# A change to a kernel

A Trainium2 kernel in raw Bass. Each change is traced through the code before it is run; then its result is given, and at the end why.

## The inputs

From the reference program:

~~~python
D_MODEL = 1024
BATCH = 1
SEQ = 256
DEPTH = 2
CTX_LEN = 256
GRID_W = 64
GLA_HEADS = 4
GLA_DK = 64
GLA_DV = 128
GLA_KW = GLA_HEADS * GLA_DK
GLA_VW = GLA_HEADS * GLA_DV
DECAY_RANK = 16
GATE_NORMALIZER = 16.0
CHUNK = 64
CONV_CH = D_MODEL - GLA_VW
CONV_K = 3
MIX_W = GLA_VW + CONV_CH
PROJ_SIZES = (GLA_KW, GLA_KW, GLA_VW, GLA_VW, DECAY_RANK, DECAY_RANK, CONV_CH, CONV_CH, CONV_CH)
PROJ_W = sum(PROJ_SIZES)
D_FF = 2816
N_EXPERTS = 8
TOP_K = 2
D_FF_EXPERT = 3584
N_DENSE = (DEPTH + 1) // 2
N_MOE = DEPTH // 2
EPS = 1e-6
kernel_name = "hybrid_gla_shortconv_moe_dit"
_drawn_inputs = setup_inputs
def setup_inputs(seed: int = 0) -> dict:
    key = jax.random.key(seed)
    ks = iter(jax.random.split(key, 32))
    nrm = lambda shape, scale: jax.random.normal(next(ks), shape, jnp.float32) * scale
    gain = lambda shape: 1.0 + nrm(shape, 0.02)
    d = D_MODEL
    return {
        "x": nrm((BATCH, SEQ, d), 1.0),
        "c": nrm((BATCH, d), 1.0),
        "ctx": nrm((BATCH, CTX_LEN, d), 1.0),
        "c_ctx": nrm((d,), 1.0),
        "w_mod": nrm((DEPTH, d, 6 * d), d ** -0.5),
        "b_mod": nrm((DEPTH, 6 * d), 0.02),
        "g_mix_pre": gain((DEPTH, d)),
        "g_mix_post": gain((DEPTH, d)),
        "w_in": nrm((DEPTH, d, PROJ_W), d ** -0.5),
        "w_decay": nrm((DEPTH, 2, DECAY_RANK, GLA_KW), DECAY_RANK ** -0.5),
        "b_decay": nrm((DEPTH, 2, GLA_KW), 0.5),
        "gla_norm": gain((DEPTH, GLA_DV)),
        "conv_w": nrm((DEPTH, CONV_K, CONV_CH), CONV_K ** -0.5),
        "w_out": nrm((DEPTH, MIX_W, d), MIX_W ** -0.5),
        "g_ffn_pre": gain((DEPTH, d)),
        "g_ffn_post": gain((DEPTH, d)),
        "w1": nrm((N_DENSE, d, D_FF), d ** -0.5),
        "w3": nrm((N_DENSE, d, D_FF), d ** -0.5),
        "w2": nrm((N_DENSE, D_FF, d), D_FF ** -0.5),
        "w_router": nrm((N_MOE, d, N_EXPERTS), d ** -0.5),
        "e_w1": nrm((N_MOE, N_EXPERTS, d, D_FF_EXPERT), d ** -0.5),
        "e_w3": nrm((N_MOE, N_EXPERTS, d, D_FF_EXPERT), d ** -0.5),
        "e_w2": nrm((N_MOE, N_EXPERTS, D_FF_EXPERT, d), D_FF_EXPERT ** -0.5),
    }
def setup_inputs(seed=0):
    import zlib
    import numpy as np
    out = dict(_drawn_inputs(seed))
    spreads = {}
    factors = {'gla_norm': 4.047}
    for name, (base, spread) in spreads.items():
        noise = np.random.default_rng([zlib.crc32(name.encode()), seed]).standard_normal(out[name].shape)
        drawn = base * np.exp(spread * noise) if base else spread * noise
        out[name] = __import__('jax').numpy.asarray(drawn.astype(out[name].dtype))
    for name, factor in factors.items():
        out[name] = (out[name] * factor).astype(out[name].dtype)
    return out
~~~

## The kernel

This version passes the check below. Parts that the changes do not touch are left out, as marked.

~~~python
from contextlib import ExitStack
import numpy as np
import concourse.bass as bass
from concourse import mybir
F32 = mybir.dt.float32
BF16 = mybir.dt.bfloat16
F32R = mybir.dt.float32r
I32 = mybir.dt.int32
U8 = mybir.dt.uint8
ALU = mybir.AluOpType
ACT = mybir.ActivationFunctionType
SILU = "silu_and_others"
LOG_AND_EXP = "natural_log_exp_and_others"
AX_X = mybir.AxisListType.X
P = 128
D = 1024
KD = D // P
CTX, SEQ = 256, 256
TOK = CTX + SEQ
TT = SEQ // P
DEPTH = 2
HEADS, DK, DV = 4, 64, 128
# ... lines 23 to 30 left out
JF = DFF // P
NE = 8
DFE = 3584
# ... lines 34 to 47 left out
RINGW = ROWS_AT + 1024
UNITS = 2 * JF
PAIRS = KD // 2
IN_UNITS = []
# ... lines 52 to 57 left out
BLK = 512
NB = DFE // BLK
PIECES = 6
PIECE = 4 * BLK
# ... lines 62 to 75 stand in the diff
STEPS = 2 * NB
# ... lines 77 to 88 stand in the diff
    eng.br_cond(chosen < FEW + 1, f"{tag}_few_in0", f"{tag}_wide_in0")
# ... lines 90 to 97 left out
        narrow_next = mid(e)
# ... lines 99 to 164 left out
    turn = [0]
# ... lines 166 to 190 left out
        blocks = range(4) if L == 0 else range(2, 4)
# ... lines 192 to 262 left out
def hybrid_backbone(nc, x, c, ctx_in, c_ctx, w_mod, b_mod, g_mix_pre, g_mix_post, w_in, w_decay, b_decay, gla_norm,
# ... lines 264 to 268 left out
    for n, (name, bank, chunks) in enumerate(uses):
# ... lines 270 to 281 left out
    for half in range(2):
# ... lines 283 to 293 left out
    with ExitStack() as stack:
        def sb(name, shape, dt=F32):
            return stack.enter_context(nc.sbuf_tensor(name, shape, dt))
        def sem(name):
            return stack.enter_context(nc.semaphore(name))
# ... lines 299 to 302 left out
        ring, ring_r = sb_twice("ring", [P, RINGW])
# ... lines 304 to 306 left out
        with nc.sbuf_tensor("below_rounded", [P, JF * TOK], F32):
            with nc.sbuf_tensor("work_rounded", [P, WORK - JF * TOK], F32R) as work_r:
# ... lines 309 to 312 left out
        ident = sb("ident", [P, P])
# ... lines 314 to 329 left out
        ps = [stack.enter_context(nc.psum_tensor(f"ps{i}", [P, 512], F32)) for i in range(8)]
# ... lines 331 to 362 left out
        xsel = part(2048, KD, P)
        xsel_high = part(0, KD, P, of=work_r)
        xsel_low = part(1024, KD, P, of=work_r)
        xsel2 = part(JF * TOK + 1024, KD, P)
# ... lines 367 to 374 left out
        esg = part(10240, 2, BLK)
        slotno = part(6144, 256)
        before = part(6400, P)
        tie = part(6528, NE * NE)
        rank_words = part(6592, 2, TT, NE * NE)
        last_place = WORK - PIECE
        spare_words = mixT[:, :, :].rearrange("p a b -> p (a b)")
# ... lines 382 to 389 stand in the diff
        highs = [x_low[:, 0:4, :].rearrange("p a b -> p (a b)"), x_low[:, 4:8, :].rearrange("p a b -> p (a b)"),
# ... lines 391 to 453 left out
        piece_in = [sem(f"piece_in{i}") for i in range(ESLOTS)]
        piece_free = [sem(f"piece_free{i}") for i in range(ESLOTS)]
        high_ready = sem("high_ready")
        high_used = sem("high_used")
        low_ready = sem("low_ready")
# ... lines 459 to 464 left out
        xsel_low_ready = sem("xsel_low_ready")
        swt_ready = sem("swt_ready")
        swt_done = sem("swt_done")
        extra_ready = sem("extra_ready")
        extra_done = sem("extra_done")
        gu_ready = sem("gu_ready")
        egate_ready = sem("egate_ready")
        esg_ready = sem("esg_ready")
        hid_ready = sem("hid_ready")
        turn_ready = sem("turn_ready")
        eh_ready = sem("eh_ready")
# ... lines 476 to 479 left out
        sum_done = sem("sum_done")
# ... lines 481 to 495 left out
        for name, tiles in sums:
# ... lines 497 to 556 left out
        def piece_words(e, key, of=ring):
            s = piece(e, key)[0]
            if s == ESLOTS - 2:
                return (rounded_words if of is ring_r else spare_words)[:, 0:PIECE]
# ... lines 561 to 566 stand in the diff
        free_count = [0] * ESLOTS
        freed_by = {}
        for e_ in range(NE):
# ... lines 570 to 578 stand in the diff
                else:
                    free_count[s_] += 1
                    freed_by[e_, key_] = (piece_free[s_], free_count[s_])
        def frees(ins, e, key):
            if freed_by[e, key][0] is piece_free[piece(e, key)[0]]:
                ins.then_inc(piece_free[piece(e, key)[0]], 1)
# ... lines 585 to 595 stand in the diff
            return w[0, expert, r0:r0 + tiles * P, a:a + n].rearrange("e (k p) n -> p (e k) n", p=P)
# ... lines 597 to 603 left out
        def _(sp):
# ... lines 605 to 644 left out
            for e in range(NE):
# ... lines 646 to 649 left out
                for key in ORDER:
                    s, turn_ = piece(e, key)
                    if turn_ == 0 and s < 2 * SLOTS:
                        sp.wait_ge(tile_ready, chunk_last[last_chunk[s // 2]] + 1)
                    elif turn_ == 0:
                        wait_tile(sp, ("mcol", 1, 11) if s == ESLOTS - 3 else ("y", 1, KD - 1))
                    else:
# ... lines 657 to 668 stand in the diff
                        sp.dma_start(dst, src).then_inc(piece_in[s], 16)
            for i in range(4):
                wait_drained(sp, ("out", i))
# ... lines 672 to 687 left out
        def _(pe):
# ... lines 689 to 1058 left out
            def last_gather(e):
                if e + 1 < NE:
# ... lines 1061 to 1141 stand in the diff
                add_slots(e, lambda s, half: yslot[H * half:H * half + H, 0:512],
                          lambda s, half: swt_up[H:2 * H, :] if half else swt[0:H, e % 2, :], 1)
                last_gather(e)
            def mid(e):
# ... lines 1146 to 1152 stand in the diff
                    for part_ in parts:
                        pe.wait_ge(high_ready, n + 1)
                        for q in part_:
                            cols = slice(q * BLK, (q + 1) * BLK)
                            pe.matmul(outs[q], high[q], w_high_[:, cols], start=q < first, stop=False,
                                      skip_group_check=True)
                            ins = pe.matmul(outs[q], low[q], w_high_[:, cols], start=False, stop=False,
                                            skip_group_check=True)
                        if part_ is parts[-1]:
                            ins.then_inc(high_used, 1)
# ... lines 1163 to 1196 stand in the diff
                    pe.wait_ge(eh_ready, e * STEPS + 2 * b + 2)
                    pe.wait_ge(eh_low_ready, e * STEPS + 2 * b + 2)
                    for i in range(2):
                        js = [2 * i + q // 2 for q in range(4)]
                        ins = piece_product(("dn", b, i), [ps[q % 2][:] for q in range(4)],
                                            [eh_high[:, b % 2, j * P:(j + 1) * P] for j in js],
                                            [eh_low[:, b % 2, j * P:(j + 1) * P] for j in js],
                                            2 if b == 0 and i == 0 else 0, 2 if b == NB - 1 and i == 1 else 0,
                                            ((0, 2), (1, 3)) if b == NB - 1 and i == 1 else (range(4),))
                    return ins
# ... lines 1207 to 1232 stand in the diff
                add_slots(e, lambda s, half: yslot[:, half * 512:(half + 1) * 512],
                          lambda s, half: swt[:, e % 2, :], 1, FAR_SUMS)
                if e == NE - 1:
                    pe.wait_ge(sum_done, 4 * NE)
            def big(e):
# ... lines 1238 to 1250 left out
                pe.wait_ge(swt_done, e + 1)
                for t in range(TT):
# ... lines 1253 to 1262 stand in the diff
                                key = ("dn", b, i)
                                wait_piece(pe, e, key)
                                for jj in range(2):
                                    j = 2 * i + jj
                                    for half in range(2):
                                        o = jj * D + half * BLK
                                        ins = pe.matmul(ps[half][:], big_eh[:, 2 * t + b % 2, j * P:(j + 1) * P],
                                                        piece_words(e, key)[:, o:o + BLK],
                                                        start=(j == 0), stop=(j == 3), skip_group_check=True)
# ... lines 1272 to 1310 stand in the diff
                pe.wait_ge(y_vector, STEPS * (e + 1))
# ... lines 1312 to 1330 left out
        def _(act):
# ... lines 1332 to 1484 left out
                wait_tile(act, ("P", L, len(LEVELS), 3))
# ... lines 1486 to 1553 left out
                wait_tile(act, ("gate", i))
# ... lines 1555 to 1562 left out
            def take_gather(e, to):
                act.wait_ge(gather_ready, 2 * e + 2)
                act.copy(to[:, 4:8, :], ps[5][:].rearrange("p (m t) -> p m t", m=4)).then_inc(xsel_scalar, 1)
            def few(e):
# ... lines 1567 to 1583 stand in the diff
            def mid(e):
                narrow_next = act.mark_branch_hint_location()
                def split(n):
                    if n < PER:
                        at_ = e * PER + n
                        wait_piece(act, e, ORDER[n])
# ... lines 1590 to 1601 stand in the diff
                    act.wait_ge(turn_ready, e * STEPS + 2 * b + 2)
                    act.copy(eh_high[:, b % 2, :], ps[6 + b % 2][:]).then_inc(eh_ready, 2)
                for n in range(PER + 2):
                    if n == 2:
# ... lines 1606 to 1634 stand in the diff
            def rest():
                for n, (t, half) in enumerate(SUMS):
                    i = 2 * t + half
                    act.wait_ge(sum_done, 4 * (NE - 1) + n + 1)
# ... lines 1639 to 1647 left out
        def _(dve):
# ... lines 1649 to 1684 left out
            def low_part(dst, src, high):
                return dve.tensor_tensor(dst, src, high, ALU.subtract)
# ... lines 1687 to 1878 left out
                        wait_tile(dve, ("P", L, s - 1, 3))
# ... lines 1880 to 1942 left out
                wait_tile(dve, ("P", L, len(LEVELS) - 1, 3))
# ... lines 1944 to 2117 left out
            def select(e):
                if e >= 2:
                    dve.wait_ge(sum_done, 4 * (e - 1))
                for t in range(TT):
                    one_hot = (small[:, 2:4, :] if e else place)[:, t, e:e + 1]
                    part_of = (small[:, 4:6, :] if e else share)[:, t, e:e + 1]
                    dve.tensor_scalar(selg[:, e % 2, t, :], slotno, one_hot, None,
                                      ALU.is_equal).then_inc(sel_ready, 1)
                    dve.tensor_scalar(selw[:, e % 2, t, :], slotno, one_hot, part_of,
                                      ALU.is_equal, ALU.mult).then_inc(sel_ready, 1)
            def arrange():
                R = NE - 1
# ... lines 2130 to 2182 left out
            def few(e):
                H = FEW
                dve.sem_inc(extra_done, 3)
                dve.sem_inc(low_ready, PER)
                dve.sem_inc(eh_low_ready, STEPS)
# ... lines 2188 to 2202 stand in the diff
                    take_weights(e + 1)
            def few_end(e):
                H = FEW
# ... lines 2206 to 2208 left out
            def mid(e):
                narrow_next = dve.mark_branch_hint_location()
                dve.sem_inc(extra_done, 3)
                def split(n):
# ... lines 2213 to 2227 stand in the diff
                             eh_high[:, b % 2, :].bitcast(F32)).then_inc(eh_low_ready, 2)
                for n in range(PER + 2):
                    if n == 2:
                        dve.wait_ge(xsel_scalar, e + 1)
                        low_part(xsel_low[:, 4:8, :], ps[5][:].rearrange("p (m t) -> p m t", m=4),
# ... lines 2233 to 2246 stand in the diff
                dve.wait_ge(y_ready, STEPS * (e + 1))
                dve.tensor_copy(yslot[:, 512:1024], ps[1][:]).then_inc(y_vector, STEPS)
                add_slots(e, FAR_SUMS)
                return narrow_next
            def big(e):
# ... lines 2252 to 2254 left out
                for half in range(2):
                    dve.wait_ge(extra_ready, 3 * e + half + 1)
                    dve.tensor_copy(xsel2[:, 4 * half:4 * half + 4, :],
# ... lines 2258 to 2265 stand in the diff
                                dve.wait_ge(y_vector, e * STEPS + 2 * (b - 1) + t + 1)
                            for half in range(2):
                                y = (yslot2 if t else yslot)[:, half * 512:(half + 1) * 512]
                                if b == 0:
                                    ins = dve.tensor_copy(y, ps[half][:])
                                else:
                                    ins = dve.tensor_tensor(y, y, ps[half][:], ALU.add)
# ... lines 2273 to 2292 stand in the diff
                add_slots(e)
# ... lines 2294 to 2336 left out
~~~

## The check

Each version is built for the chip and then run in the instruction-level simulator with its race detector on. The run must end, and the outputs must be finite and agree with the reference within bounds. A version can fail by a data race, a semaphore race, a deadlock, NaN or inf, wrong values, a read of memory that it has not written, or a refusal by the build. The simulator fills memory that was never written with NaN and refuses most reads of bytes that still belong to an earlier tile. The race detector takes semaphore waits and drains, with what follows from them, as order. Queue order serves between TensorE's matmuls and transposes, except in the row-tile case below; on another engine it does not order a compute instruction's write after an earlier compute instruction's read, whatever the distance. It also counts as data races, when nothing orders them, two engines on one PSUM bank and 32-partition quadrant, reads included; two matmuls from different row tiles of one tiling mode into one bank and quadrant; and two Pool instructions in which different Q7 cores both read or both write the same 16 partitions, the cores being counted from each operand's start partition. A wait on an engine's compute instruction covers its earlier compute instructions. Most reads of SBUF or PSUM bytes last written under another tensor's name are refused, padding included.

## Change 1, to the kernel above

~~~diff
--- before.py
+++ after.py
@@ -62,14 +62,17 @@
 ESLOTS = RINGW // PIECE + 2
 WORK = 15360
 FEW = 64
-SPANS = [[b for b in (2 * s, 2 * s + 1) if b < NB] for s in range((NB + 1) // 2)]
+SPANS = [[0, 1, 2, 3], [4, 5, 6]]
 NS = len(SPANS)
-ROUNDS = [2 * KD // (4 // len(blocks)) for blocks in SPANS]
 def gate_up(s):
-    return [("gu", s, i) for i in range(ROUNDS[s])]
-def downs(s):
-    return [("dn", b, i) for b in SPANS[s] for i in range(2)]
-ORDER = sum([gate_up(s) + (downs(s - 1) if s else []) for s in range(NS)], []) + downs(NS - 1)
+    return [(w, s, k) for w in "gu" for k in range(KD)]
+def gates(s):
+    return gate_up(s)[:KD]
+def ups(s):
+    return gate_up(s)[KD:]
+def downs(*blocks):
+    return [("dn", b, i) for b in blocks for i in range(2)]
+ORDER = gates(0) + ups(0) + gates(1) + downs(0, 1) + ups(1) + downs(2, 3, 4, 5, 6)
 PLACE = {piece: n for n, piece in enumerate(ORDER)}
 PER = len(ORDER)
 HIGHS = 3
@@ -77,12 +80,12 @@
 SUMS = [(t, half) for half in range(2) for t in range(2)]
 NEAR_SUMS, FAR_SUMS = (2, 3, 6, 7), (0, 1, 6, 7)
 def big_step(b, t):
-    blocks = SPANS[b // 2]
-    return 4 * (b // 2) + t * len(blocks) + b % 2
-gates_end = [("gu", s, ROUNDS[s] - 2) for s in range(NS)]
-ups_end = [("gu", s, ROUNDS[s] - 1) for s in range(NS)]
-turns_at = {("gu", s, ROUNDS[s] // 2 - 1): SPANS[s - 1] for s in range(1, NS)}
-turns_at["dn", NB - 3, 1] = SPANS[NS - 1]
+    s = 0 if b in SPANS[0] else 1
+    return 2 * SPANS[s][0] + t * len(SPANS[s]) + b - SPANS[s][0]
+gates_at = {("g", 0, KD - 1): (0, 1), ("u", 0, 0): (2, 3), ("g", 1, KD - 1): (4, 5), ("u", 1, KD // 2): (6,)}
+hidden_at = {("u", 0, KD - 1): (0, 1), ("g", 1, 0): (2, 3), ("u", 1, KD - 1): (4, 5), ("dn", 2, 0): (6,)}
+turns_at = {("g", 1, KD // 2 - 1): (0, 1), ("u", 1, KD // 2 - 1): (2, 3), ("dn", 2, 1): (4,), ("dn", 3, 1): (5,),
+            ("dn", 4, 1): (6,)}
 def lay_out(nc, eng, tag, count_of, few_head, few, few_end, mid, mid_end, big, rest):
     root = nc.cur_bb
     chosen = count_of(eng, 0)
@@ -382,8 +385,13 @@
         hid = sq
         eh = spare_words[:, PIECE:PIECE + 2 * BLK].rearrange("p (a n) -> p a n", a=2)
         big_words = hT[:, :, :].rearrange("p a b -> p (a b)")
-        big_hid = big_words[:, 0:4 * BLK].rearrange("p (a n) -> p a n", a=4)
-        big_eh = big_words[:, 4 * BLK:8 * BLK].rearrange("p (a n) -> p a n", a=4)
+        big_eh = spare_words[:, PIECE:PIECE + 4 * BLK].rearrange("p (a n) -> p a n", a=4)
+        def hidden_words(b):
+            return esg[:, b % 4, :] if b % 4 < 2 else hid[:, b % 4 - 2, :]
+        def big_hidden(b, t):
+            if b == NB - 1:
+                return esg[:, t, :]
+            return big_words[:, (4 * t + b % 4) * BLK:(4 * t + b % 4 + 1) * BLK]
         rounded_words = x_high[:, :, :].rearrange("p a b -> p (a b)")
         eh_high = rounded_words[:, PIECE:PIECE + 2 * BLK].rearrange("p (a n) -> p a n", a=2)
         eh_low = rounded_words[:, PIECE + 2 * BLK:PIECE + 4 * BLK].rearrange("p (a n) -> p a n", a=2)
@@ -561,6 +569,8 @@
             if s == ESLOTS - 1:
                 return work_r[:, last_place - JF * TOK:] if of is ring_r else work[:, last_place:]
             return of[:, s * PIECE:(s + 1) * PIECE]
+        def piece_width(key):
+            return PIECE if key[0] == "dn" else BLK * len(SPANS[key[1]])
         def wait_piece(eng, e, key):
             s, turn_ = piece(e, key)
             eng.wait_ge(piece_in[s], 16 * (turn_ + 1))
@@ -570,9 +580,9 @@
             for key_ in ORDER:
                 s_ = piece(e_, key_)[0]
                 kind_, n_, i_ = key_
-                if kind_ == "gu" and i_ == ROUNDS[n_] - 2:
+                if kind_ == "g" and i_ == KD - 1:
                     freed_by[e_, key_] = (egate_ready, e_ * STEPS + 2 * SPANS[n_][-1] + 2)
-                elif kind_ == "gu" and i_ == ROUNDS[n_] - 1:
+                elif kind_ == "u" and i_ == KD - 1:
                     freed_by[e_, key_] = (gu_ready, e_ * STEPS + 2 * SPANS[n_][-1] + 2)
                 elif key_ == ("dn", NB - 1, 1):
                     freed_by[e_, key_] = (y_ready, STEPS * (e_ + 1))
@@ -585,11 +595,13 @@
         def wait_free(eng, at_):
             eng.wait_ge(*freed_by[at_ // PER, ORDER[at_ % PER]])
         def gate_bank(b):
-            return ps[2 + b % 2]
+            return ps[(2, 3, 6, 4, 2, 3, 4)[b]]
         def up_bank(b):
-            return ps[3] if len(SPANS[b // 2]) == 1 else ps[6 + b] if b < 2 else ps[4 + b % 2]
-        def narrow_bank(b):
-            return ps[(4 if b // 2 == 1 else 2) + b % 2]
+            return ps[(7, 5, 0, 1, 5, 2, 3)[b]]
+        def narrow_bank(w, b):
+            return ps[(2 if w == "g" else 4) + b // 2 % 2]
+        def narrow_turn_bank(b):
+            return ps[7 if b == 2 else 6]
         def rows(w, a, n):
             return w[:, a:a + n].rearrange("(k p) n -> p k n", p=P)
         def expert_rows(w, expert, r0, tiles, a, n):
@@ -657,12 +669,11 @@
                         wait_free(sp, e * PER + PLACE[key] - ESLOTS)
                     dst = piece_words(e, key)
                     kind, n, i = key
-                    if kind == "gu":
-                        tiles = 4 // len(SPANS[n])
-                        width = PIECE // tiles
-                        w = e_w3 if i % 2 else e_w1
-                        src = expert_rows(w, expert, (i // 2) * tiles * P, tiles, 2 * BLK * n, width)
-                        sp.dma_start(dst.rearrange("p (k n) -> p k n", k=tiles), src).then_inc(piece_in[s], 16)
+                    if kind in "gu":
+                        width = BLK * len(SPANS[n])
+                        w = e_w3 if kind == "u" else e_w1
+                        src = expert_rows(w, expert, i * P, 1, BLK * SPANS[n][0], width)
+                        sp.dma_start(dst[:, 0:width].rearrange("p (k n) -> p k n", k=1), src).then_inc(piece_in[s], 16)
                     else:
                         r0 = n * BLK + i * 2 * P
                         src = e_w2[0, expert, r0:r0 + 2 * P, :].rearrange("e (p k) n -> p (e k n)", k=2)
@@ -1061,81 +1072,89 @@
                     gather(e + 1, 1)
             def every_second(a, j):
                 return a.rearrange("p (i c q) -> p i q c", i=2, q=2)[:, j // 2, j % 2]
-            def few_hidden(e, s, part_):
+            def few_hidden(e, w, s, part_):
                 H = FEW
-                blocks = SPANS[s]
-                tiles = 4 // len(blocks)
-                if part_ == 0 and s >= 2:
-                    pe.wait_ge(hid_ready, e * STEPS + 2 * (SPANS[2][0] if s == 3 else SPANS[0][-1]) + 2)
-                half = ROUNDS[s] // 2
-                for i in range(part_ * half, (part_ + 1) * half, 2):
-                    pair = [("gu", s, i + w) for w in range(2)]
-                    for key in pair:
-                        wait_piece(pe, e, key)
-                    for kk in range(tiles):
-                        k = (i // 2) * tiles + kk
-                        for n, b in enumerate(blocks):
-                            at_ = (kk * len(blocks) + n) * BLK
-                            for w in range(2):
-                                ins = pe.matmul(narrow_bank(b)[H * w:H * w + H, :], xsel[:, k, 0:H],
-                                                piece_words(e, pair[w])[:, at_:at_ + BLK],
-                                                start=(k == 0), stop=(k == KD - 1), skip_group_check=True)
-                                if kk == tiles - 1 and b == blocks[-1]:
-                                    frees(ins, e, pair[w])
-                                    if k == KD - 1:
-                                        ins.then_inc(gu_ready if w else egate_ready, 2 * len(blocks))
+                for k in range(part_ * (KD // 2), (part_ + 1) * (KD // 2)):
+                    key = (w, s, k)
+                    wait_piece(pe, e, key)
+                    words = piece_words(e, key)
+                    for b in SPANS[s][::2]:
+                        n = BLK if b + 1 in SPANS[s] else BLK // 2
+                        for side in range(2):
+                            o = (b - SPANS[s][0]) * BLK + side * n
+                            ins = pe.matmul(narrow_bank(w, b)[H * side:H * side + H, 0:n], xsel[:, k, 0:H],
+                                            words[:, o:o + n], start=(k == 0), stop=(k == KD - 1),
+                                            skip_group_check=True)
+                    frees(ins, e, key)
+                    if k == KD - 1:
+                        ins.then_inc(gu_ready if w == "u" else egate_ready, 2 * len(SPANS[s]))
             def few_head(e, settled):
                 pe.wait_ge(xsel_vector, e + 1)
                 if e and settled:
                     pe.wait_ge(sum_done, 4 * e)
-                few_hidden(e, 0, 0)
+                few_hidden(e, "g", 0, 0)
             def few(e):
                 H = FEW
                 pe.sem_inc(extra_ready, 3)
                 pe.sem_inc(high_used, PER)
                 def turn(b):
-                    pe.wait_ge(hid_ready, e * STEPS + 2 * b + 2)
-                    if b >= 2:
-                        pe.wait_ge(eh_ready, e * STEPS + 2 * (b - 2) + 2)
-                    for q in range(2):
-                        ins = pe.transpose(ps[6 + b % 2][:, q * P:(q + 1) * P],
-                                           hid[:, b % 2, 0:2 * P].rearrange("p (c q) -> p q c", q=2)[:, q], ident[:])
-                    ins.then_inc(turn_ready, 2)
-                def down(b, parts=(0, 1)):
-                    pe.wait_ge(eh_ready, e * STEPS + 2 * b + 2)
-                    for i in parts:
+                    acc = narrow_turn_bank(b)
+                    if b == NB - 1:
+                        pe.wait_ge(hid_ready, e * STEPS + 2 * b + 2)
+                        pe.wait_ge(eh_ready, e * STEPS + 2 * b)
+                        for q in range(2):
+                            ins = pe.transpose(acc[:, q * P:(q + 1) * P],
+                                               hid[:, 1, 0:2 * P].rearrange("p (c q) -> p q c", q=2)[:, q], ident[:])
+                        ins.then_inc(turn_ready, 2)
+                    else:
+                        pe.wait_ge(hid_ready, e * STEPS + 2 * b + 4)
+                        if b >= 4:
+                            pe.wait_ge(eh_ready, e * STEPS + 2 * b - 4)
+                        for j in range(4):
+                            ins = pe.transpose(acc[:, j * P:(j + 1) * P], every_second(hid[:, b // 2 % 2, :], j),
+                                               ident[:])
+                        ins.then_inc(turn_ready, 4)
+                def down(b):
+                    pe.wait_ge(eh_ready, e * STEPS + (2 * b + 2 if b == NB - 1 else 4 * (b // 2) + 4))
+                    for i in range(2):
                         key = ("dn", b, i)
                         wait_piece(pe, e, key)
                         for jj in range(2):
                             j = 2 * i + jj
+                            at_ = (jj * 2 + i) * H if b == NB - 1 else j * P + b % 2 * H
                             for half in range(2):
                                 o = jj * D + half * BLK
-                                ins = pe.matmul(ps[0][H * half:H * half + H, :],
-                                                eh[:, b % 2, ((j % 2) * 2 + j // 2) * H:][:, 0:H],
+                                ins = pe.matmul(ps[0][H * half:H * half + H, :], eh[:, b // 2 % 2, at_:at_ + H],
                                                 piece_words(e, key)[:, o:o + BLK],
                                                 start=(b == 0 and j == 0), stop=(b == NB - 1 and j == 3),
                                                 skip_group_check=True)
                         frees(ins, e, key)
                     return ins
                 pe.wait_ge(xsel_scalar, e + 1)
-                few_hidden(e, 0, 1)
-                for s in range(1, NS):
-                    few_hidden(e, s, 0)
-                    if e and s == 1:
-                        pe.wait_ge(sum_done, 4 * e)
-                    for b in SPANS[s - 1]:
-                        turn(b)
-                    few_hidden(e, s, 1)
-                    if s < NS - 1:
-                        for b in SPANS[s - 1]:
-                            down(b)
+                few_hidden(e, "g", 0, 1)
+                few_hidden(e, "u", 0, 0)
+                few_hidden(e, "u", 0, 1)
+                pe.wait_ge(esg_ready, e * STEPS + 2 * len(SPANS[0]))
+                few_hidden(e, "g", 1, 0)
+                if e:
+                    pe.wait_ge(sum_done, 4 * e)
+                turn(0)
+                turn(2)
+                few_hidden(e, "g", 1, 1)
+                down(0)
+                down(1)
+                pe.wait_ge(hid_ready, e * STEPS + 2 * len(SPANS[0]))
+                few_hidden(e, "u", 1, 0)
+                few_hidden(e, "u", 1, 1)
+                down(2)
+                turn(4)
                 next_gather(e)
-                down(NB - 3)
-                down(NB - 2, (0,))
+                down(3)
+                turn(NB - 1)
+                down(4)
                 if e + 1 < NE:
                     turn_weights(e + 1)
-                turn(NB - 1)
-                down(NB - 2, (1,))
+                down(5)
                 down(NB - 1).then_inc(y_ready, STEPS)
             def few_end(e):
                 H = FEW
@@ -1146,7 +1165,8 @@
                 if e:
                     narrow_next = pe.mark_branch_hint_location()
                 pe.sem_inc(extra_ready, 3)
-                def piece_product(key, outs, high, low, first, last, parts=(range(4),)):
+                def piece_product(key, outs, high, low, first, last, parts=None):
+                    parts = parts or (range(len(outs)),)
                     n = e * PER + PLACE[key]
                     w_high_ = highs[n % HIGHS]
                     w_low_ = piece_words(e, key, ring_r)
@@ -1163,34 +1183,26 @@
                         pe.wait_ge(low_ready, n + 1)
                         for q in part_:
                             ins = pe.matmul(outs[q], high[q], w_low_[:, q * BLK:(q + 1) * BLK], start=False,
-                                            stop=q >= 4 - last, skip_group_check=True)
+                                            stop=q >= len(outs) - last, skip_group_check=True)
                         if len(parts) > 1:
                             ins.then_inc(y_ready, STEPS // 2)
                     frees(ins, e, key)
                     return ins
-                def hidden(s, part_):
+                def hidden(w, s, part_):
                     blocks = SPANS[s]
                     nb = len(blocks)
-                    tiles = 4 // nb
-                    half = ROUNDS[s] // 2
-                    for i in range(part_ * half, (part_ + 1) * half):
-                        if i == 0 and s:
-                            pe.wait_ge(esg_ready, e * STEPS + 2 * SPANS[s - 1][-1] + 2)
-                        if i == 1 and s >= 2:
-                            pe.wait_ge(hid_ready, e * STEPS + 2 * SPANS[s - 1][-1] + 2)
-                        bank_of_ = up_bank if i % 2 else gate_bank
-                        ks = [(i // 2) * tiles + q // nb for q in range(4)]
-                        ins = piece_product(("gu", s, i), [bank_of_(blocks[q % nb])[:] for q in range(4)],
-                                            [xsel_high[:, k, :] for k in ks], [xsel_low[:, k, :] for k in ks],
-                                            nb if i < 2 else 0, nb if i >= ROUNDS[s] - 2 else 0)
-                        if i >= ROUNDS[s] - 2:
-                            ins.then_inc(gu_ready if i % 2 else egate_ready, 2 * nb)
+                    outs = [(up_bank if w == "u" else gate_bank)(b)[:] for b in blocks]
+                    for k in range(part_ * (KD // 2), (part_ + 1) * (KD // 2)):
+                        ins = piece_product((w, s, k), outs, [xsel_high[:, k, :]] * nb, [xsel_low[:, k, :]] * nb,
+                                            nb if k == 0 else 0, nb if k == KD - 1 else 0)
+                    if part_:
+                        ins.then_inc(gu_ready if w == "u" else egate_ready, 2 * nb)
                 def turn(b):
                     pe.wait_ge(hid_ready, e * STEPS + 2 * b + 2)
                     if b >= 2:
                         pe.wait_ge(eh_low_ready, e * STEPS + 2 * (b - 2) + 2)
                     for j in range(4):
-                        ins = pe.transpose(ps[6 + b % 2][:, j * P:(j + 1) * P], every_second(hid[:, b % 2, :], j),
+                        ins = pe.transpose(ps[6 + b % 2][:, j * P:(j + 1) * P], every_second(hidden_words(b), j),
                                            ident[:])
                     ins.then_inc(turn_ready, 2)
                 def down(b):
@@ -1207,26 +1219,39 @@
                 pe.wait_ge(xsel_vector, e + 1)
                 if e:
                     pe.wait_ge(sum_done, 4 * e)
-                for s in range(NS):
-                    hidden(s, 0)
-                    if s:
-                        for b in SPANS[s - 1]:
-                            turn(b)
-                    else:
-                        pe.wait_ge(xsel_low_ready, e + 1)
-                    hidden(s, 1)
-                    if e == 0 and s == 0:
-                        narrow_next = pe.mark_branch_hint_location()
-                    if s and s < NS - 1:
-                        for b in SPANS[s - 1]:
-                            down(b)
+                hidden("g", 0, 0)
+                pe.wait_ge(xsel_low_ready, e + 1)
+                hidden("g", 0, 1)
+                if e == 0:
+                    narrow_next = pe.mark_branch_hint_location()
+                pe.wait_ge(swt_done, e + 1)
+                hidden("u", 0, 0)
+                hidden("u", 0, 1)
+                pe.wait_ge(esg_ready, e * STEPS + 2 * len(SPANS[0]))
+                hidden("g", 1, 0)
+                turn(0)
+                turn(1)
+                hidden("g", 1, 1)
+                pe.wait_ge(hid_ready, e * STEPS + 2 * len(SPANS[0]))
+                down(0)
+                down(1)
+                pe.wait_ge(esg_ready, e * STEPS + 2 * (NB - 1))
+                hidden("u", 1, 0)
+                turn(2)
+                turn(3)
+                hidden("u", 1, 1)
+                down(2)
+                turn(4)
+                pe.wait_ge(esg_ready, e * STEPS + STEPS)
                 next_gather(e)
-                down(NB - 3)
-                turn(NB - 1)
-                down(NB - 2)
+                down(3)
+                turn(5)
+                down(4)
+                turn(6)
+                down(5)
                 if e + 1 < NE:
                     turn_weights(e + 1)
-                down(NB - 1)
+                down(6)
                 last_gather(e)
                 return narrow_next
             def mid_end(e):
@@ -1253,10 +1278,10 @@
                     ins = pe.transpose(ps[7][:, t * P:(t + 1) * P], selw[:, e % 2, t, P:2 * P], ident[:])
                 ins.then_inc(extra_ready, 1)
                 pe.wait_ge(extra_done, 3 * (e + 1))
-                def down(s):
-                    for b in SPANS[s]:
+                def down(*blocks):
+                    for b in blocks:
                         for t in range(2):
-                            pe.wait_ge(eh_ready, e * STEPS + big_step(b, t) + 1)
+                            pe.wait_ge(eh_ready, e * STEPS + 2 * b + t + 1)
                             if b or t:
                                 pe.wait_ge(y_vector, e * STEPS + 2 * b + t)
                             for i in range(2):
@@ -1272,39 +1297,51 @@
                                 if t == 1 and i == 0:
                                     frees(ins, e, key)
                             ins.then_inc(y_ready, 1)
-                def turn(s):
-                    for t in range(2):
-                        for b in SPANS[s]:
+                def turn(*blocks):
+                    for b in blocks:
+                        for t in range(2):
                             pe.wait_ge(hid_ready, e * STEPS + big_step(b, t) + 1)
-                            pe.wait_ge(eh_ready, e * STEPS + big_step(b, t))
+                            if b or t:
+                                pe.wait_ge(eh_ready, e * STEPS + 2 * b + t)
                             for j in range(4):
-                                ins = pe.transpose(ps[6 + b % 2][:, j * P:(j + 1) * P],
-                                                   every_second(big_hid[:, 2 * t + b % 2, :], j), ident[:])
+                                ins = pe.transpose(ps[6 + t][:, j * P:(j + 1) * P], every_second(big_hidden(b, t), j),
+                                                   ident[:])
                             ins.then_inc(turn_ready, 1)
-                for s in range(NS):
+                def hidden(w, s, t):
                     nb = len(SPANS[s])
-                    tiles = 4 // nb
-                    for t in range(2):
-                        x = xsel2 if t else xsel
-                        if s or t:
-                            pe.wait_ge(hid_ready, e * STEPS + big_step(SPANS[s][0], t))
-                        for i in range(ROUNDS[s]):
-                            key = ("gu", s, i)
-                            wait_piece(pe, e, key)
-                            for q in range(4):
-                                k = (i // 2) * tiles + q // nb
-                                acc = ps[2 + 2 * (i % 2) + q % nb]
-                                ins = pe.matmul(acc[:], x[:, k, :], piece_words(e, key)[:, q * BLK:(q + 1) * BLK],
-                                                start=(k == 0), stop=(k == KD - 1))
-                            if t == 1:
-                                frees(ins, e, key)
-                            if t == 1 and i == ROUNDS[s] - 2:
-                                ins.then_inc(egate_ready, 2 * nb)
-                        ins.then_inc(gu_ready, nb)
+                    for k in range(KD):
+                        key = (w, s, k)
+                        wait_piece(pe, e, key)
+                        for q in range(nb):
+                            ins = pe.matmul(ps[2 + q][:], (xsel2 if t else xsel)[:, k, :],
+                                            piece_words(e, key)[:, q * BLK:(q + 1) * BLK],
+                                            start=(k == 0), stop=(k == KD - 1))
+                        if t == 1:
+                            frees(ins, e, key)
+                    ins.then_inc(gu_ready if w == "u" else egate_ready, nb)
+                def gate_and_up(s, between=lambda: None):
+                    first, nb = e * STEPS + 2 * SPANS[s][0], len(SPANS[s])
                     if s:
-                        down(s - 1)
-                    turn(s)
-                down(NS - 1)
+                        pe.wait_ge(hid_ready, first)
+                    hidden("g", s, 0)
+                    pe.wait_ge(esg_ready, first + nb)
+                    hidden("g", s, 1)
+                    pe.wait_ge(esg_ready, first + 2 * nb)
+                    between()
+                    hidden("u", s, 0)
+                    pe.wait_ge(hid_ready, first + nb)
+                    hidden("u", s, 1)
+                def first_downs():
+                    down(0, 1)
+                    turn(2, 3)
+                gate_and_up(0)
+                turn(0, 1)
+                gate_and_up(1, first_downs)
+                down(2, 3)
+                turn(4, 5)
+                down(4, 5)
+                turn(6)
+                down(6)
                 next_gather(e)
                 if e + 1 < NE:
                     turn_weights(e + 1)
@@ -1567,17 +1604,29 @@
                 H = FEW
                 act.sem_inc(high_ready, PER)
                 take_gather(e, xsel)
-                for blocks in SPANS:
-                    for b in blocks:
-                        act.wait_ge(gu_ready, e * STEPS + 2 * b + 2)
-                        if b >= 2:
-                            act.wait_ge(hid_ready, e * STEPS + 2 * (b - 2) + 2)
-                        act.activation(esg[H:2 * H, b % 2, :], narrow_bank(b)[0:H, :], ACT.Silu).then_inc(esg_ready, 2)
-                    if e == NE - 1 and blocks is SPANS[-1]:
-                        act.preload_act_table_set(LOG_AND_EXP)
-                    for b in blocks:
-                        act.wait_ge(turn_ready, e * STEPS + 2 * b + 2)
-                        act.copy(eh[:, b % 2, 0:256], ps[6 + b % 2][:, 0:256]).then_inc(eh_ready, 2)
+                def gate(b):
+                    n = BLK // 2 if b == NB - 1 else BLK
+                    blocks = 1 if b == NB - 1 else 2
+                    act.wait_ge(egate_ready, e * STEPS + 2 * (b + blocks))
+                    if b >= 4:
+                        act.wait_ge(hid_ready, e * STEPS + 2 * (b - 2))
+                    act.activation(esg[:, b // 2 % 2, 0:n], narrow_bank("g", b)[:, 0:n],
+                                   ACT.Silu).then_inc(esg_ready, 2 * blocks)
+                def turned(b):
+                    n = BLK // 2 if b == NB - 1 else BLK
+                    blocks = 1 if b == NB - 1 else 2
+                    act.wait_ge(turn_ready, e * STEPS + 2 * (b + blocks))
+                    act.copy(eh[:, b // 2 % 2, 0:n], narrow_turn_bank(b)[:, 0:n]).then_inc(eh_ready, 2 * blocks)
+                gate(0)
+                gate(2)
+                turned(0)
+                turned(2)
+                gate(4)
+                gate(NB - 1)
+                if e == NE - 1:
+                    act.preload_act_table_set(LOG_AND_EXP)
+                turned(4)
+                turned(NB - 1)
             def few_end(e):
                 act.wait_ge(y_ready, STEPS * (e + 1))
                 act.copy(yslot[0:FEW, 0:512], ps[0][0:FEW, :]).then_inc(y_scalar, STEPS)
@@ -1590,12 +1639,13 @@
                         if at_ >= HIGHS:
                             act.wait_ge(high_used, at_ - HIGHS + 1)
                             act.wait_ge(low_ready, at_ - HIGHS + 1)
-                        act.copy(highs[at_ % HIGHS], piece_words(e, ORDER[n])).then_inc(high_ready, 1)
+                        cols = slice(0, piece_width(ORDER[n]))
+                        act.copy(highs[at_ % HIGHS][:, cols], piece_words(e, ORDER[n])[:, cols]).then_inc(high_ready, 1)
                 def gate(b):
                     act.wait_ge(egate_ready, e * STEPS + 2 * b + 2)
-                    if b >= 2:
-                        act.wait_ge(hid_ready, e * STEPS + 2 * (b - 2) + 2)
-                    act.activation(esg[:, b % 2, :], gate_bank(b)[:], ACT.Silu).then_inc(esg_ready, 2)
+                    if b >= 4:
+                        act.wait_ge(turn_ready, e * STEPS + 2 * (b - 4) + 2)
+                    act.activation(hidden_words(b), gate_bank(b)[:], ACT.Silu).then_inc(esg_ready, 2)
                     if e == NE - 1 and b == NB - 1:
                         act.preload_act_table_set(LOG_AND_EXP)
                 def turned(b):
@@ -1606,29 +1656,32 @@
                         take_gather(e, xsel_high)
                     split(n)
                     used = ORDER[n - 2] if n >= 2 else None
-                    if used in gates_end:
-                        for b in SPANS[used[1]]:
-                            gate(b)
-                    if used in turns_at:
-                        for b in turns_at[used]:
-                            turned(b)
+                    for b in gates_at.get(used, ()):
+                        gate(b)
+                    for b in turns_at.get(used, ()):
+                        turned(b)
                 act.wait_ge(y_ready, STEPS * e + STEPS // 2)
                 act.copy(yslot[:, 0:512], ps[0][:]).then_inc(y_scalar, STEPS)
                 return narrow_next
             def big(e):
                 act.sem_inc(high_ready, PER)
                 take_gather(e, xsel)
-                for blocks in SPANS:
+                def gate(s):
                     for t in range(2):
-                        for b in blocks:
-                            act.wait_ge(gu_ready, e * STEPS + big_step(blocks[-1], t) + 1)
-                            if big_step(b, t) >= 2:
-                                act.wait_ge(hid_ready, e * STEPS + big_step(b, t) - 1)
-                            act.activation(esg[:, b % 2, :], ps[2 + b % 2][:], ACT.Silu).then_inc(esg_ready, 1)
-                    for t in range(2):
-                        for b in blocks:
-                            act.wait_ge(turn_ready, e * STEPS + big_step(b, t) + 1)
-                            act.copy(big_eh[:, 2 * t + b % 2, :], ps[6 + b % 2][:]).then_inc(eh_ready, 1)
+                        act.wait_ge(egate_ready, e * STEPS + 2 * SPANS[s][0] + (t + 1) * len(SPANS[s]))
+                        for q, b in enumerate(SPANS[s]):
+                            if b in (4, 5):
+                                act.wait_ge(turn_ready, e * STEPS + 2 * (b - 4) + t + 1)
+                            act.activation(big_hidden(b, t), ps[2 + q][:], ACT.Silu).then_inc(esg_ready, 1)
+                def turned(*blocks):
+                    for b in blocks:
+                        for t in range(2):
+                            act.wait_ge(turn_ready, e * STEPS + 2 * b + t + 1)
+                            act.copy(big_eh[:, 2 * t + b % 2, :], ps[6 + t][:]).then_inc(eh_ready, 1)
+                gate(0)
+                turned(0, 1)
+                gate(1)
+                turned(2, 3, 4, 5, 6)
                 act.sem_inc(y_scalar, STEPS)
                 if e == NE - 1:
                     act.preload_act_table_set(LOG_AND_EXP)
@@ -2188,15 +2241,17 @@
                 dve.sem_inc(xsel_low_ready, 1)
                 dve.wait_ge(swt_done, e + 1)
                 dve.tensor_copy(swt_up[H:2 * H, :], swt[0:H, e % 2, :])
-                for b in range(NB):
-                    dve.wait_ge(esg_ready, e * STEPS + 2 * b + 2)
-                    if b >= 2:
-                        dve.wait_ge(turn_ready, e * STEPS + 2 * (b - 2) + 2)
-                    for q in range(2):
-                        cols = slice(q * 256, (q + 1) * 256)
-                        dve.tensor_tensor(hid[H * q:H * q + H, b % 2, 0:256], esg[H:2 * H, b % 2, cols],
-                                          narrow_bank(b)[H:2 * H, cols], ALU.mult).then_inc(hid_ready, 1)
-                    if b == 1 and e + 1 < NE:
+                for b in (0, 2, 4, NB - 1):
+                    n = BLK // 2 if b == NB - 1 else BLK
+                    blocks = 1 if b == NB - 1 else 2
+                    dve.wait_ge(esg_ready, e * STEPS + 2 * (b + blocks))
+                    dve.wait_ge(gu_ready, e * STEPS + 2 * (b + blocks))
+                    if b >= 4:
+                        dve.wait_ge(turn_ready, e * STEPS + 2 * (b - 2))
+                    x = b // 2 % 2
+                    dve.tensor_tensor(hid[:, x, 0:n], esg[:, x, 0:n], narrow_bank("u", b)[:, 0:n],
+                                      ALU.mult).then_inc(hid_ready, 2 * blocks)
+                    if b == 2 and e + 1 < NE:
                         select(e + 1)
                 if e + 1 < NE:
                     take_gather(e + 1)
@@ -2213,15 +2268,13 @@
                     if n < PER:
                         at_ = e * PER + n
                         dve.wait_ge(high_ready, at_ + 1)
-                        low_part(piece_words(e, ORDER[n], ring_r), piece_words(e, ORDER[n]),
-                                 highs[at_ % HIGHS].bitcast(F32)).then_inc(low_ready, 1)
+                        cols = slice(0, piece_width(ORDER[n]))
+                        low_part(piece_words(e, ORDER[n], ring_r)[:, cols], piece_words(e, ORDER[n])[:, cols],
+                                 highs[at_ % HIGHS][:, cols].bitcast(F32)).then_inc(low_ready, 1)
                 def gate(b):
                     dve.wait_ge(esg_ready, e * STEPS + 2 * b + 2)
                     dve.wait_ge(gu_ready, e * STEPS + 2 * b + 2)
-                    if b >= 2:
-                        dve.wait_ge(turn_ready, e * STEPS + 2 * (b - 2) + 2)
-                    dve.tensor_tensor(hid[:, b % 2, :], esg[:, b % 2, :], up_bank(b)[:],
-                                      ALU.mult).then_inc(hid_ready, 2)
+                    dve.tensor_tensor(hidden_words(b), hidden_words(b), up_bank(b)[:], ALU.mult).then_inc(hid_ready, 2)
                 def turned(b):
                     dve.wait_ge(eh_ready, e * STEPS + 2 * b + 2)
                     low_part(eh_low[:, b % 2, :], ps[6 + b % 2][:],
@@ -2233,14 +2286,12 @@
                                  xsel_high[:, 4:8, :].bitcast(F32)).then_inc(xsel_low_ready, 1)
                     split(n)
                     used = ORDER[n - 2] if n >= 2 else None
-                    if used in ups_end:
-                        for b in SPANS[used[1]]:
-                            gate(b)
-                    if used == ("gu", 1, 5) and e + 1 < NE:
+                    for b in hidden_at.get(used, ()):
+                        gate(b)
+                    if used == ("g", 1, 5) and e + 1 < NE:
                         select(e + 1)
-                    if used in turns_at:
-                        for b in turns_at[used]:
-                            turned(b)
+                    for b in turns_at.get(used, ()):
+                        turned(b)
                 if e + 1 < NE:
                     take_gather(e + 1)
                     take_weights(e + 1)
@@ -2258,8 +2309,8 @@
                                     ps[4 + half][:].rearrange("p (m t) -> p m t", m=4)).then_inc(extra_done, 1)
                 dve.wait_ge(extra_ready, 3 * e + 3)
                 dve.tensor_copy(swt2, ps[7][:, 0:SEQ]).then_inc(extra_done, 1)
-                def add(s):
-                    for b in SPANS[s]:
+                def add(*blocks):
+                    for b in blocks:
                         for t in range(2):
                             dve.wait_ge(y_ready, e * STEPS + 2 * b + t + 1)
                             if b:
@@ -2273,20 +2324,19 @@
                             ins.then_inc(y_vector, 1)
                         if b < NB - 1:
                             dve.sem_inc(piece_free[piece(e, ("dn", b, 1))[0]], 1)
-                for s, blocks in enumerate(SPANS):
+                def gate(s):
                     for t in range(2):
-                        for b in blocks:
+                        dve.wait_ge(gu_ready, e * STEPS + 2 * SPANS[s][0] + (t + 1) * len(SPANS[s]))
+                        for q, b in enumerate(SPANS[s]):
                             dve.wait_ge(esg_ready, e * STEPS + big_step(b, t) + 1)
-                            if s:
-                                dve.wait_ge(turn_ready, e * STEPS + big_step(b - 2, t) + 1)
-                            up = ps[4 + b % 2]
-                            dve.tensor_tensor(big_hid[:, 2 * t + b % 2, :], esg[:, b % 2, :], up[:],
-                                              ALU.mult).then_inc(hid_ready, 1)
-                    if s:
-                        add(s - 1)
-                    if s == 1 and e + 1 < NE:
-                        select(e + 1)
-                add(NS - 1)
+                            h = big_hidden(b, t)
+                            dve.tensor_tensor(h, h, ps[2 + q][:], ALU.mult).then_inc(hid_ready, 1)
+                gate(0)
+                add(0, 1)
+                gate(1)
+                if e + 1 < NE:
+                    select(e + 1)
+                add(2, 3, 4, 5, 6)
                 if e + 1 < NE:
                     take_gather(e + 1)
                     take_weights(e + 1)
~~~

### Trace

1. Hunks in order.
- SPANS becomes [0,1,2,3],[4,5,6]. Pieces are ("g"/"u", s, k), one K-tile each. ORDER is g0 (0–7), u0 (8–15), g1 (16–23), dn0–1 (24–27), u1 (28–35), dn2–6 (36–45), so PER = 46. big_step and the trigger tables follow.
- big_eh moves to spare_words; hidden_words and big_hidden are new.
- piece_width, freed_by keys and bank maps change; narrow_turn_bank is new.
- SP loads `dst[:, 0:width]`.
- PE few/mid/big, ACT few/mid/big and DVE few/mid/big are rewritten around egate, gu, esg, hid, turn, eh and y.

2. Loads. Span 0 width is 2048 = PIECE from column 0. Span 1 is 1536 from column 2048, ending at 3584 = DFE. Do the unwritten 512 words of a span 1 slot get read? `cols = slice(0, piece_width(...))` bounds ACT and DVE; PE reads q < 3, and few's b=6 reads o = 1024 + side*256, ending at 1536. Closed. DVE writes each low part over the same columns PE then reads.

3. Frees. g k=7 is freed at egate 8 or 14, u k=7 at gu 8 or 14. Few and mid increment 2*len (8, then 6). Big increments 4, 4, 3, 3, so 8 comes only after t=1. `frees` then adds nothing for those keys. In big, dn(b,1) is freed by DVE after y_ready for t=1, with b<6, as the table expects. Each path consumes pieces in ORDER. Big holds 8 pieces through two passes; the old span also had 8 rounds over two passes.

4. Few, arithmetic. Banks: gates 2,3,2,3 and ups 4,5,4,5 for b = 0,2,4,6. Partitions 0–63 hold block b, 64–127 block b+1; b=6 splits its 512 columns into two 256-wide sides. A transpose puts side s in columns j*128 + s*64, and `at_ = j * P + b % 2 * H` reads exactly that. For b=6, `(jj * 2 + i) * H` is q=jj, side=i, matching rows r0+2p+jj with i the 256-row half. Values agree.

5. Few, counts. ACT esg: 4, 8, 12, 14. DVE hid: 4, 8, 12, 14. PE turn: 4, 8, 12, 14; eh likewise. g1 rewrites banks 2,3 after esg 8. u1 rewrites banks 4,5 after hid 8. gate(4) overwrites esg 0 after hid 4 and gate(6) overwrites esg 1 after hid 8. hid slot 0 at b=4 waits turn 4; slot 1 at b=6 waits turn 8. turn(4) reuses ps6 after eh 4, turn(6) after eh 12. turned(4) overwrites eh 0 after turn 12, which PE issues after down(0), down(1); turned(6) follows down(3). No count is unreachable: turn(4) needs hid 12, which needs gu 12, and u1 ends before it.

6. Few, bank reuse around the gather. Does next_gather hit ps5 while DVE still reads up(6) there, since hid 14 is awaited only in `turn(NB - 1)`? The printed last_gather issues `gather(e + 1, 1)`, and ACT takes that half from ps5 after gather_ready 2e+2. The first half therefore points to ps4 (its body is left out). ps4 held up(4), and turn(4) waited hid 12. ps5 is written at the end, after hid 14. At the next expert u0 writes ps4/ps5 after xsel_vector and xsel_scalar. Closed as far as printed. turn_weights comes after down(4), whose eh 12 implies turned(2) has left ps7.

7. Few before sum_done. g0 and u0 now precede `pe.wait_ge(sum_done, 4 * e)`. g0's banks 2,3 were already used in few_head; u0 uses 4,5, in neither NEAR_SUMS nor FAR_SUMS. Turns on 6,7 and down on 0 come after the wait.

8. Mid, banks. g0: 2,3,6,4; u0: 7,5,0,1; g1: 2,3,4; u1: 5,2,3.
- g0 on 6 and 4 follows sum_done and xsel_vector. u0 on ps5 follows xsel_low_ready, so both readers of the gather are done; ps7 follows swt_done, which DVE's take_weights reaches before waiting on the prior y.
- g1 waits esg 8: banks 2,3,4 and 6 are read. turn(0) in ps6 is then free. turn(1) in ps7 waits hid 4, so up(0) is read.
- down(0) on ps0/ps1 waits hid 8, covering ups 2,3 and also ps5.
- u1 on 2,3 waits esg 12. next_gather on ps4 waits esg 14, covering gate 6.
- turn(4) waits hid 10, so ps5 is free by last_gather. turn(6) waits hid 14, so banks 2,3 are clear for an unsettled few_head.

9. Mid, buffers. hidden_words gives esg0, esg1, hid0, hid1, esg0, esg1, hid0. `act.wait_ge(turn_ready, e * STEPS + 2 * (b - 4) + 2)` makes 4,5,6 follow transposes 0,1,2. DVE multiplies in place after esg and gu; PE waits hid. turned(2) writes eh_high 0 after turn(2), which follows down(0).

10. Mid, deadlock. ACT at n=9 has split piece 9 and waits for piece 7's egate; PE needs no more. DVE at n=17 waits gu after piece 15. PE wants esg 8 before piece 16: ACT gave it at n=10. At n=21 ACT and DVE take turns 0,1, which PE issues after piece 19. At n=25 ACT waits egate 10 and 12 (piece 23). At n=33 turned(2,3) follows piece 31; gate(6) at n=34 wants turn 6, already met. DVE's gates 4,5 at n=37 want gu after piece 35. turned(4), (5), (6) at n = 39, 41, 43 follow down(2), (3), (4), whose pieces 37, 39, 41 are split. No cycle.

11. Mid accumulation. Each output is a separate bank, opened at k=0 by the first high product; `parts or (range(len(outs)),)` handles three blocks. The Trainium skill says first_mm clears its whole bank on its quadrants; no other group shares it, and few's two halves lie in different quadrants.

12. Big. Gates for t=0 fill banks 2–5; PE waits esg 4 before t=1, esg 8 before ups, hid 4 before ups t=1. Span 1: hid 8, esg 11, esg 14, hid 11. Does first_downs block DVE? DVE runs add(0,1) between its gates, and PE's down(0,1) follows esg 14, needing only eh from turned(0,1), issued before ACT's gate(1). Closed. gate(1) waits turn 2(b-4)+t+1 before overwriting slots of blocks 0,1; b=6 uses esg. turn(2) follows down(0,1), turn(4) down(2,3), turn(6) down(4,5), so big_eh slots are free. Banks 6,7 wait the earlier eh count.

13. Extent. big_words reaches 8*512 = 4096 as before. big_eh ends at 4096 words of mixT, whose shape is left out; x_high, used as the matching spare piece, already reaches 4096 for eh_low. A smaller mixT would be refused, but no printed line suggests it.

14. Legality. New DVE operations have one PSUM input; ACT and DVE operands start at partition 0; no Pool instruction is added.

15. Weighing. No printed ordering fails. The riskiest new access is mid's reuse of ps4 by the gather after gate 6, closed by `pe.wait_ge(esg_ready, e * STEPS + STEPS)`. Residual doubt lies in the left-out gather bodies and mixT's size. The version is expected to pass.

Verdict before the run: it passes the check (chance of passing: 83 in 100).

### Result

The version passed the check. It also gave the right result on a Trainium2 chip.

## Why change 1 passed

A near version failed with a data race:

~~~text
PsumBankConflict: PSUM bank conflict (core 0): PE WRITE(ps7) and the earlier DVE READ(ps7) both use PSUM bank 7, partitions 0-31, and nothing orders them: the earlier instruction is DVE instruction #1005 and engine PE is only synchronized with DVE instructions through #1004.
Prior Instruction I-25881 : DVE TensorCopy wait:S[swt_ready]>=1 out=[dt.float32@work_set+7168:[[15360, 128], [1, 256]]] in=[dt.float32@ps7_set:[[512, 128], [1, 256]]]  update:S[swt_done]++1
[cut]
~~~

From that version to this one:

~~~diff
--- before.py
+++ after.py
@@ -596,9 +596,11 @@
             eng.wait_ge(*freed_by[at_ // PER, ORDER[at_ % PER]])
         def gate_bank(b):
-            return ps[(2, 3, 6, 7, 2, 3, 4)[b]]
+            return ps[(2, 3, 6, 4, 2, 3, 4)[b]]
         def up_bank(b):
-            return ps[(4, 5, 0, 1, 5, 2, 3)[b]]
+            return ps[(7, 5, 0, 1, 5, 2, 3)[b]]
         def narrow_bank(w, b):
             return ps[(2 if w == "g" else 4) + b // 2 % 2]
+        def narrow_turn_bank(b):
+            return ps[7 if b == 2 else 6]
         def rows(w, a, n):
             return w[:, a:a + n].rearrange("(k p) n -> p k n", p=P)
@@ -1097,7 +1099,8 @@
                 pe.sem_inc(high_used, PER)
                 def turn(b):
-                    acc = ps[6 + b // 2 % 2]
+                    acc = narrow_turn_bank(b)
                     if b == NB - 1:
                         pe.wait_ge(hid_ready, e * STEPS + 2 * b + 2)
+                        pe.wait_ge(eh_ready, e * STEPS + 2 * b)
                         for q in range(2):
                             ins = pe.transpose(acc[:, q * P:(q + 1) * P],
@@ -1222,8 +1225,8 @@
                 if e == 0:
                     narrow_next = pe.mark_branch_hint_location()
+                pe.wait_ge(swt_done, e + 1)
                 hidden("u", 0, 0)
                 hidden("u", 0, 1)
                 pe.wait_ge(esg_ready, e * STEPS + 2 * len(SPANS[0]))
-                pe.wait_ge(hid_ready, e * STEPS + 2)
                 hidden("g", 1, 0)
                 turn(0)
@@ -1614,5 +1617,5 @@
                     blocks = 1 if b == NB - 1 else 2
                     act.wait_ge(turn_ready, e * STEPS + 2 * (b + blocks))
-                    act.copy(eh[:, b // 2 % 2, 0:n], ps[6 + b // 2 % 2][:, 0:n]).then_inc(eh_ready, 2 * blocks)
+                    act.copy(eh[:, b // 2 % 2, 0:n], narrow_turn_bank(b)[:, 0:n]).then_inc(eh_ready, 2 * blocks)
                 gate(0)
                 gate(2)
~~~

The easiest break is bank 7 at the start of mid. For each expert PE transposes the selection weights into ps7 and DVE copies them out, raising `swt_done`. The passing version writes ps7 first in `hidden("u", 0, 0)`, because `up_bank(0)` is ps7, and just before it stands `pe.wait_ge(swt_done, e + 1)`.

The near version gave ps7 to gate block 3, and the waits printed before `hidden("g", 0, 0)` were `xsel_vector`, plus `sum_done` when e > 0; its first high products add only `high_ready`, which ACT raises. Where the order is printed, DVE runs `take_gather` before `take_weights`, so the `xsel_vector` wait does not reach the later weights copy. The copy in the message waits for `swt_ready` at 1, which fits expert 0, where no `sum_done` wait stands. This fits the message: the DVE read of ps7 is #1005, raises `swt_done`, and PE is ordered only through #1004. The message does not print the PE instruction; likely it is the gate product of block 3. Few's near `turn(2)` also wrote ps7, but after hid counts that DVE raises after its own `swt_done` wait.

The new gate bank, ps4, holds gather data that `xsel_vector` covers. Its second use, by block 6, follows the esg wait of 8, which covers gate 3. In the near version ps4 also held up block 0, which DVE reads; that block has moved to ps7, so the extra `hid_ready` wait before `hidden("g", 1, 0)` could go.

The deciding rule, one bank and quadrant for two engines only with an order between them, comes from the message and the PSUM skill page.

The trace in hindsight. Step 8 decided it: "ps7 follows swt_done". Step 15 instead ranked ps4 after gate 6 as the riskiest access; the near run shows ps7 was the bank that failed.

Step 12 is false where it says down(0,1) is "needing only eh from turned(0,1)". Every step except b = 0, t = 0 also waits `y_vector` at 2b + t, so 1, 2 and 3 here, besides its pieces. DVE's `add(0, 1)` supplies those counts before its `gate(1)`, so there is still no cycle.

The result settles the doubt about mixT's size for the build. Step 6 on the gather halves, and step 13 on mixT, rested on left-out lines.

To carry over. When a change gives a PSUM bank an earlier first use in a loop body, find that bank's last reader in the previous stage and check that the wait in front covers that very instruction, not an earlier one on the same engine.
